# A change to a kernel

A Trainium2 kernel in Tile. Each change is traced through the code before it is run; then its result is given, and at the end why.

## The inputs

From the reference program:

~~~python
D_MODEL = 1024
BATCH = 1
SEQ = 512
DEPTH = 2
CHUNK = 64
Q_BLOCK = 128
PLE_DIM = 256
RMS_EPS = 1e-6
SB_HEADS = 8
SB_HEAD_DIM = 64
SB_WIDTH = SB_HEADS * SB_HEAD_DIM
DA_HEADS = 4
DA_HEAD_DIM = 64
DA_V_DIM = 2 * DA_HEAD_DIM
DA_QK_WIDTH = DA_HEADS * 2 * DA_HEAD_DIM
DA_WIDTH = DA_HEADS * DA_V_DIM
ROPE_THETA = 500000.0
ROPE_DIM = DA_HEAD_DIM // 4
N_GROUPS = 4
EXPERTS_PER_GROUP = 8
N_EXPERTS = N_GROUPS * EXPERTS_PER_GROUP
TOP_K = 2
EXPERT_HIDDEN = 256
MOE_BLOCK = 256
IN_SIZES = (SB_WIDTH, SB_WIDTH, SB_WIDTH, DA_QK_WIDTH, DA_QK_WIDTH, DA_WIDTH, D_MODEL, D_MODEL)
IN_WIDTH = sum(IN_SIZES)
IN_OFFSETS = tuple(int(o) for o in np.cumsum(IN_SIZES)[:-1])
DEPTH_2 = 1
EPS = 1e-6
D_FF = 2816
MLA_HEADS = 8
MLA_Q_RANK = 384
MLA_KV_RANK = 256
MLA_NOPE = 64
MLA_ROPE = 32
MLA_V = 64
MLA_THETA = 10000.0
MLA_WIDTH = MLA_HEADS * MLA_V
DIL_HEADS = 8
DIL_HEAD_DIM = 64
DIL_PATTERNS = ((128, 1), (512, 4), (2048, 16))
DIL_WIDTH = DIL_HEADS * DIL_HEAD_DIM
def setup_inputs(seed=0):
    out = dict(first_inputs(seed))
    for name, value in second_inputs(seed + 1).items():
        if name != "x":
            out[name + "_2"] = value
    return out
def setup_inputs(seed=0):
    import zlib
    import numpy as np
    out = dict(_drawn_inputs(seed))
    spreads = {}
    factors = {'b_router_group': 3.806, 'g_ple': 4.359, 'q_norm_g_2': 6.069, 'ffn2_post_g_2': 3.583}
    for name, (base, spread) in spreads.items():
        noise = np.random.default_rng([zlib.crc32(name.encode()), seed]).standard_normal(out[name].shape)
        drawn = base * np.exp(spread * noise) if base else spread * noise
        out[name] = __import__('jax').numpy.asarray(drawn.astype(out[name].dtype))
    for name, factor in factors.items():
        out[name] = (out[name] * factor).astype(out[name].dtype)
    return out
~~~

## The kernel

This version passes the check below. Parts that the changes do not touch are left out, as marked.

~~~python
import math
from contextlib import ExitStack
from itertools import chain
import ml_dtypes
import numpy as np
import concourse.bass as bass
from concourse import mybir
F = mybir.dt.float32
R = mybir.dt.float32r
BF = mybir.dt.bfloat16
I32 = mybir.dt.int32
U32 = mybir.dt.uint32
AF = mybir.ActivationFunctionType
ALU = mybir.AluOpType
AX = mybir.AxisListType
S = 512
NT = 4
D = 1024
KT = 8
DEPTH = 2
EPS = 1e-6
NE = 32
CAP = 64
ROUNDS = S // CAP
NRAW, NMORE = 3, 5
NSPLIT = 2
# ... lines 27 to 33 stand in the diff
    return (1.0 / (np.float32(theta) ** (np.arange(half, dtype=np.float32) / np.float32(half)))).astype(np.float32)
INV1 = (np.float32(500000.0) ** (-np.arange(0, 16, 2, dtype=np.float32) / np.float32(16))).astype(np.float32)
INV2 = _inv(500000.0, 8)
INVM = _inv(10000.0, 16)
def _cols(v):
    return np.ascontiguousarray(v.reshape(-1, 128).T)
def _stat(w, kt):
    m = w.shape[1] // 128
    return w.reshape(kt, 128, m, 128).transpose(2, 1, 0, 3).reshape(m, 128, kt * 128)
def _mov(w, kt):
    n = w.shape[1]
    return w.reshape(kt, 128, n).transpose(1, 0, 2).reshape(128, kt * n)
def _pair(a, b):
    return np.concatenate([a, b], axis=-1)
def constants():
# ... lines 49 to 51 left out
    k = np.concatenate([z(p == q), z(swap), z(p % 64 == q[:, :64]), np.broadcast_to(z(1 + np.arange(CAP)[None]), (128, CAP))], axis=1)
    tri = np.concatenate([-z(p >= q), z(p < q)], axis=1)
    r = np.arange(128)
    rot = r % 64 < 16
    cst = np.stack([np.where(rot, INV1[r % 8], 0), np.where(rot, INV2[r % 8], 0), rot * np.where(r % 16 < 8, -1.0, 1.0),
                    rot, ~rot, INVM[r % 16], np.where(r % 32 < 16, -1.0, 1.0)], axis=1)
    kb = np.concatenate([z(p == q), np.where(q <= p, NEGBIG, 0.0), np.where((p < 64) & (q >= 64), NEGBIG, 0.0)], axis=1)
    d = np.arange(S)[None] - np.arange(S)[:, None]
    cnt = sum((z((d % n == 0) & (np.abs(d) <= w // 2)) for w, n in ((128, 1), (512, 4), (2048, 16))), np.zeros((S, S)))
    tiles = lambda a: a.reshape(NT, 128, S).transpose(1, 0, 2)
    f = lambda a, dt=np.float32: np.ascontiguousarray(a.astype(dt))
    return {"k32": f(k), "tri": f(tri), "cst": f(cst), "kbf": f(kb, BF16), "cnt": f(tiles(cnt), BF16),
            "neg": f(tiles(np.where(cnt == 0, NEGBIG, 0.0)), BF16)}
def layouts(i):
# ... lines 66 to 71 left out
    vec, at = [], {}
    def col(name, v):
        c = _cols(v)
        at[name] = (sum(x.shape[1] for x in vec), c.shape[1])
        vec.append(c)
# ... lines 77 to 89 left out
    wi, br, wo, pg, pw, wr, ex = [], [], [], [], [], [], []
    two = lambda t: t.reshape(-1, 2, 128, t.shape[2]).transpose(0, 2, 1, 3).reshape(-1, 128, 2 * t.shape[2])
    for l in range(DEPTH):
# ... lines 93 to 109 left out
        gu = np.concatenate([i["w_exp_gate"][l].reshape(NE, KT, 128, 256), i["w_exp_up"][l].reshape(NE, KT, 128, 256)],
                            axis=3).transpose(0, 2, 1, 3).reshape(NE, 128, 4096)
        dn = i["w_exp_down"][l].reshape(NE, 2, 128, 1024).transpose(0, 2, 1, 3).reshape(NE, 128, 2048)
        ex.append(np.concatenate([gu, dn], axis=2).reshape(NE, 128, 3, 2048).transpose(0, 2, 1, 3))
# ... lines 114 to 132 left out
    o["m_ukv"] = f(np.concatenate([_stat(i[n + "_2"][0], 2).transpose(1, 0, 2).reshape(128, 1024) for n in ("w_uk", "w_uv")],
                                  axis=1))
# ... lines 135 to 140 left out
    live = [[g, n, 0] for g, n in parts]
# ... lines 142 to 148 left out
        self.pool, self.bufs = pool, bufs
    def tile(self, shape, dt, tag, name, bufs=1):
        return self.pool.tile(shape, dt, tag=tag, name=name, bufs=self.bufs.get(tag, bufs))
class Ahead:
    def __init__(self, b, gain=None, back=None):
        self.b, self.gain, self.back = b, gain, back
        self.xs, self.t = [], 0
    def tile(self, x, square=True, quick=False):
        b, nc, t = self.b, self.b.nc, self.t
        if self.gain is not None:
            g = b.g(self.gain)[:, t:t + 1]
            hi, lo = b.pair()
            if quick:
                nc.vector.tensor_scalar(hi, x, g, None, op0=ALU.mult)
            else:
                nc.scalar.activation(hi, x, AF.Copy, scale=g)
            nc.vector.scalar_tensor_tensor(lo, x, g, hi.bitcast(F), op0=ALU.mult, op1=ALU.subtract)
            self.xs.append((hi, lo))
        if self.back is not None:
            nc.sync.dma_start(self.back[:, t], x)
        self.t += 1
        if square:
            self.square(t, x)
    def square(self, t, x):
        b, nc = self.b, self.b.nc
        if t == 0:
            self.sum = b.kp.tile([128, S], F, tag="ssq", name=b.name("ssq"), bufs=1)
            nc.scalar.activation(self.sum, x, AF.Square)
        else:
            sq = b.kp.tile([128, S], F, tag="ta", name=b.name("sq"), bufs=2)
            nc.scalar.activation(sq, x, AF.Square)
            if t == KT - 1:
                self.sums = [self.sum, sq]
            else:
                nc.vector.tensor_add(self.sum, self.sum, sq)
    def rstd(self, **kw):
        return self.b.rstd(self.sums, D, **kw)
# ... lines 186 to 190 left out
    def tile(self, x, square=True, quick=False):
        self.b.nc.sync.dma_start(self.out[:, self.t], x)
        self.t += 1
class Build:
    def __init__(self, tc, I, at, taps=None):
        self.tc, self.nc, self.I, self.at, self.taps = tc, tc.nc, I, at, taps
        self.ctx = ExitStack()
        self.uid = 0
        self.cp = self.ctx.enter_context(tc.tile_pool(name="const", bufs=1))
        self.pp = self.ctx.enter_context(tc.tile_pool(name="psum", bufs=1, space=bass.MemoryType.PSUM))
        self.used = [0] * 8
        self.banks(acc=2, s=3, t=3)
        self.dp = self.ctx.enter_context(tc.tile_pool(name="dram", bufs=1, space=bass.MemoryType.DRAM))
        self.xp = self.ctx.enter_context(tc.tile_pool(name="acts", bufs=1))
        self.wp = self.ctx.enter_context(tc.tile_pool(name="weights", bufs=1))
        self.kp = self.ctx.enter_context(tc.tile_pool(name="work", bufs=1))
        self.more, self.turn = None, 0
        self.wide = False
        self.behind = None
        self.first, self.pieces = None, {}
        self.set_users, self.set_load = [], None
    def name(self, s):
        self.uid += 1
        return f"{s}_{self.uid}"
    def table(self, which):
        ins = self.nc.scalar.preload_act_table_set(which)
        for i in self.set_users:
            self.order(ins, i)
        if self.set_load is not None and not self.set_users:
            self.order(ins, self.set_load)
        self.set_users, self.set_load = [], ins
    def order(self, later, earlier):
        self.tc.add_manual_dep(later.ins, earlier.ins.name,
                               mybir.DependencyInfo(mybir.DependencyClass.NoSync, mybir.DependencyReason.DATA),
                               reason="table sets")
    def act(self, out, in_, func, **kw):
        ins = self.nc.scalar.activation(out, in_, func, **kw)
        self.order(ins, self.set_load)
        self.set_users.append(ins)
        return ins
# ... lines 231 to 233 left out
    def pool(self, ctx, name, side="left", **bufs):
        return Pool(ctx.enter_context(self.tc.tile_pool(name=self.name(name), bufs=1, side=side, reuse_waits="tile")), bufs)
    def xtile(self, name="x"):
        return self.xp.tile([128, S], F, tag="x", name=self.name(name), bufs=KT)
    def pair(self, name="xs"):
        return (self.xp.tile([128, S], R, tag="xh", name=self.name(name + "h"), bufs=KT),
                self.xp.tile([128, S], R, tag="xl", name=self.name(name + "l"), bufs=KT))
    def banks(self, **n):
        banks = iter(range(8))
        self.rings = {tag: [next(banks) for _ in range(k)] for tag, k in n.items()}
        self.rings.setdefault("t", self.rings["s"])
        self.rings["wide"] = self.rings["acc"] + self.rings["s"]
    def acc(self):
        return self.ps("wide" if self.wide else "acc")
    def ps(self, tag):
        bank = min(self.rings[tag], key=lambda i: self.used[i])
        self.used[bank] = max(self.used) + 1
        return self.pp.tile([128, 512], F, tag=f"bank{bank}", name=self.name(tag), bufs=1)
    def load(self, ap, ring=None):
# ... lines 253 to 270 stand in the diff
        src = raw[:, c0:c0 + n]
        self.nc.scalar.copy(hi[:, :n], src)
        (lo_eng or self.nc.vector).tensor_sub(lo[:, :n], src, hi[:, :n].bitcast(F))
        return hi, lo
    def split512(self, t):
        return [w[:, :512] for w in self.split(t, 0, 512)]
    def parts(self, src, hi, lo, hi_eng=None, lo_eng=None):
        if (hi_eng or self.nc.scalar) is self.nc.scalar:
            self.nc.scalar.copy(hi, src)
        else:
            hi_eng.tensor_copy(hi, src)
        (lo_eng or self.nc.vector).tensor_sub(lo, src, hi.bitcast(F))
    def mm3(self, out, wh, wl, xh, xl, first, last):
        mm = self.nc.tensor.matmul
        mm(out, wh, xh, start=first, stop=False)
        mm(out, wh, xl, start=False, stop=False)
        mm(out, wl, xh, start=False, stop=last)
    def constants(self):
        nc, cp = self.nc, self.cp
        T = lambda shape, dt, name: cp.tile(shape, dt, name=name)
        def ld(name, dt=F, once=False):
            ap = self.I[name]
            t = T(list(ap.shape), dt, "in_" + name) if not once else self.kp.tile([128, 512], F, tag="ta", name=name, bufs=2)
            t = t[:, :ap.shape[1]]
# ... lines 295 to 298 left out
        self.ident, self.swap, self.fold, self.slots = k[:, 0:128], k[:, 128:256], k[:, 256:320], k[:, 320:320 + CAP]
# ... lines 300 to 305 left out
        self.negtri, self.before = T([128, 128], R, "negtri"), T([128, 128], R, "before")
        self.identr = T([128, 128], R, "identr")
# ... lines 308 to 316 left out
        lam = self.kp.tile([128, 512], F, tag="ta", name="lam", bufs=2)
# ... lines 318 to 330 left out
    def angles(self, name, pos, inv, sign, rows, tile):
        nc = self.nc
        ang, ps = tile(F), tile(I32)
        nc.sync.dma_start(ps, self.I[pos])
        nc.vector.tensor_copy(ang, ps)
        col = lambda c: self.cst[:, c:c + 1]
        nc.vector.tensor_scalar(ang, ang, col(inv), None, op0=ALU.mult)
        co, si = tile(F), ps.bitcast(F)
        self.trig(ang, co, si, tile(F), tile(F))
        nc.vector.tensor_scalar(si, si, col(sign), None, op0=ALU.mult)
# ... lines 341 to 350 left out
    def trig(self, ang, co, si, k, r):
# ... lines 352 to 357 left out
        c2 = float(np.float32(np.round((2 * math.pi - c1) * 2.0 ** 21) / 2.0 ** 21))
# ... lines 359 to 362 left out
        pi = 3.1415925
# ... lines 364 to 378 left out
        nc.vector.tensor_scalar(i, m.bitcast(I32), 1, None, op0=ALU.arith_shift_right)
        V = nc.vector
# ... lines 381 to 387 left out
        V.scalar_tensor_tensor(y, a, 5.0, y, op0=ALU.add, op1=ALU.mult)
# ... lines 389 to 408 left out
        nc.scalar.activation(out, pb, AF.Copy, scale=scale)
        return out
    def dense(self, acc, raw, c0, kt, xs, k0=0, first=True, last=True):
        done = 0
        while done < kt:
            n = min(kt - done, 8)
            wh, wl = self.pieces.pop((id(raw), c0), None) or self.split(raw, c0 + done * 128, n * 128)
            for j in range(n):
                k = done + j
                xh, xl = xs[k0 + k]
                s = slice(j * 128, (j + 1) * 128)
                self.mm3(acc, wh[:, s], wl[:, s], xh, xl, first and k == 0, last and k == kt - 1)
            done += n
# ... lines 422 to 427 left out
    def to_tokens(self, acc, pool):
        nc = self.nc
        raw = pool.tile([128, 512], F, tag="tsp", name=self.name("raw2"), bufs=2)
        nc.scalar.copy(raw, acc)
        pt = self.ps("t")
# ... lines 433 to 445 left out
    def roped(self, acc, scale, rb, tab, pool, tag):
        nc = self.nc
        T = lambda t: pool.tile([128, 512], F, tag=t, name=self.name(t), bufs=3)
        f, c = T("tsp"), T("ta")
        nc.vector.scalar_tensor_tensor(f, acc, scale, rb, op0=ALU.mult, op1=ALU.mult)
# ... lines 451 to 459 left out
        self.parts(f, hi, lo, lo_eng=self.nc.gpsimd)
        return hi, lo
    def sticks(self, q, k, vs, m, pool, y):
        nc = self.nc
        mm = nc.tensor.matmul
# ... lines 465 to 467 left out
        rows = [slice(64 * h, 64 * h + 64) for h in heads]
        sps = {}
        for kts in ((3, 2), (1,), (0,)):
# ... lines 471 to 483 left out
            for h, z in enumerate(zs):
                ta = pool.tile([128, 512], F, tag="ta", name=self.name("ta"), bufs=2)[:, :w]
# ... lines 486 to 511 left out
    def differential(self, q, k, vs, lam, gs, pool, y):
        nc = self.nc
        mm = nc.tensor.matmul
        (qh, ql), (kh, kl) = q, k
        at = [pool.tile([128, 512], F, tag="u", name=self.name("at"), bufs=12) for _ in range(NT)]
        for qts in ((0, 1), (2,), (3,)):
# ... lines 518 to 521 left out
            ss = [self.ps("s")[:, :w] for _ in range(2)]
# ... lines 523 to 531 left out
            st = pool.tile([128, 3, len(qts), 2], F, tag=f"dst{len(qts)}", name=self.name("dst"), bufs=2)
            es = []
            for j, s in enumerate(ss):
                e = pool.tile([128, 512], F, tag="ta", name=self.name("ta"), bufs=2)
# ... lines 536 to 542 left out
            pt = self.ps("t")
# ... lines 544 to 558 left out
        of = pool.tile([128, 512], F, tag="tw", name=self.name("tw"), bufs=2)
        nc.scalar.copy(of, o)
        sq = pool.tile([128, 512], F, tag="ta", name=self.name("ta"), bufs=2)
# ... lines 562 to 564 left out
        nc.vector.scalar_tensor_tensor(y, of, gs, rb, op0=ALU.mult, op1=ALU.mult)
    def merge(self, ya, yb, back, pool, gates, branches, tile_of, rb, bias=None):
# ... lines 567 to 572 left out
                hi = yp.tile([128, S], R, tag="yh", name=self.name("yh"), bufs=8)
                lo = yp.tile([128, S], R, tag="yl", name=self.name("yl"), bufs=8)
# ... lines 575 to 601 left out
    def mixer1(self, l, pre, back):
        nc, tc = self.nc, self.tc
        with ExitStack() as c0:
          with ExitStack() as c:
            pool = self.pool(c, "mix", ta=3, tsp=3, tw=3, **{f"sp{i}{k}": 2 for i in "hl" for k in range(3)})
            W = self.I["w_in"][l]
            xs = pre.xs
# ... lines 609 to 615 left out
            def values(c0, vs):
                vs += [U() for _ in range(NT)]
                for m in range(4):
                    if m % 2 == 0:
                        raw = self.load(W[c0 + m // 2])
                    pt = self.to_tokens(tile_of(raw, m % 2), pool)
                    for t in range(NT):
                        nc.scalar.activation(vs[t][:, m * 128:(m + 1) * 128], pt[:, t * 128:(t + 1) * 128], AF.Copy,
                                             scale=r[:, t:t + 1])
# ... lines 625 to 635 left out
            gs = pool.tile([128, 1], F, tag="gs", name=self.name("gs"), bufs=1)
# ... lines 637 to 657 left out
            for m in range(4):
                ms = slice(m * 128, (m + 1) * 128)
                parts = [(self.sticks(*qks[m], va, m, pool, ya[m]), 3)]
# ... lines 661 to 663 left out
                weave(*parts)
          self.banks(acc=2, s=3, t=3)
          with ExitStack() as c:
            pool = self.pool(c, "br")
            x, merged = self.merge(ya, yb, back, pool, lambda m: self.load(W[12 + m]), lambda m: self.load(self.I["w_br"][l, m]),
                                   tile_of, rb)
            nxt = self.before_experts(l)
            for m in range(KT):
                if m % 2 == 0:
                    raw = self.load(self.I["w_o"][l, m // 2])
                acc = self.acc()
                self.dense(acc, raw, (m % 2) * 1024, KT, merged)
                nc.vector.tensor_add(x[m], acc, x[m])
                nxt.tile(x[m])
            self.wide = False
        return x, nxt
    def before_experts(self, l):
        nc = self.nc
        V = nc.vector
        self.ct, self.ce = ExitStack(), ExitStack()
        self.behind = None
        tok = self.pool(self.ct, "tok", "right")
        early = self.pool(self.ce, "early", "right")
        B = lambda shape, dt, tag, bufs=1: early.tile(shape, dt, tag=tag, name=self.name(tag), bufs=bufs)
        wf = B([128, KT, 36], F, "wf")
        nc.sync.dma_start(wf.rearrange("p k n -> p (k n)"), self.I["w_rt"][l])
        wr = B([128, KT, 128], R, "wr")
        nc.gpsimd.memset(wr.bitcast(F), 0.0)
        V.tensor_copy(wr[:, :, 0:36], wf)
        V.tensor_sub(wr[:, :, 36:72], wf, wr[:, :, 0:36].bitcast(F))
        fold36 = B([128, 36], F, "fold36")
# ... lines 695 to 721 stand in the diff
        order = lambda: tc.manual_schedule(engines={ET.PE, ET.Activation, ET.DVE})
        chunk = lambda e, q: ahead.pop(0) if ahead else self.load(W[l, e, q])
        raws, parts = {}, {}
        def split(e, n, lo_eng=None):
            if n % 2 == 0:
                raws[e, n // 2] = chunk(e, n // 2)
# ... lines 728 to 734 stand in the diff
        turns = {}
        def other(pool, shape, dt, tag):
            turns[tag] = 1 - turns.get(tag, 1)
            return pool(shape, dt, f"{tag}{turns[tag]}")
        def gather(n, rk):
            oh = other(P, [128, NT, GR, CAP], R, "oh")[:, :, :n]
            for t in range(NT):
                V.tensor_tensor(oh[:, t], self.slots[:, None, :].to_broadcast([128, n, CAP]),
                                rk[:, t, :, None].to_broadcast([128, n, CAP]), op=ALU.is_equal)
            tags.reverse()
            xe = [self.xp.tile([128, GR, 128], R, tag=tags[0], name=self.name("xe"), bufs=KT)[:, :n] for k in range(KT)]
            rs = other(P, [128, GR, CAP], F, "rs")[:, :n]
            def steps():
                w = n * CAP
                for k in range(KT):
                    pg = self.ps("t")
                    ks = slice(k * 128, (k + 1) * 128)
                    for i, hx in enumerate(self.rows):
                        for t in range(NT):
                            mm(pg[:, i * w:(i + 1) * w], hx[:, t, ks], oh[:, t].rearrange("p e s -> p (e s)"),
                               start=(i == 0 and t == 0), stop=(i == 1 and t == NT - 1), skip_group_check=True)
                    src = pg[:, 0:2 * w].rearrange("p (i e s) -> p e i s", i=2, e=n)
# ... lines 757 to 759 left out
                    else:
                        nc.scalar.copy(dst, src)
                    yield
                pr = self.ps("t")
                for i in range(2):
                    for t in range(NT):
                        mm(pr[:, 0:n * CAP], rr[:, t, i:i + 1].to_broadcast([128, 128]), oh[:, t].rearrange("p e s -> p (e s)"),
                           start=(i + t == 0), stop=(i == 1 and t == NT - 1))
                nc.scalar.copy(rs.rearrange("p e s -> p (e s)"), pr[:, 0:n * CAP])
                yield
            return oh, xe, rs, steps()
        def hidden(xe, weights, out):
            acc = self.ps("acc")
            for k in range(KT):
                wh, wl = weights(k)
                mm(acc, xe(k), wh, start=(k == 0), stop=False)
                mm(acc, xe(k), wl, start=False, stop=(k == KT - 1))
                if k % 2:
                    yield
# ... lines 779 to 785 stand in the diff
            hid = X([128, 4, CAP], F, "hid", 2)
            V.tensor_tensor(hid, pf[:, 0:4 * CAP].rearrange("p (j s) -> p j s", j=4), rs[:, None, :].to_broadcast([128, 4, CAP]),
                            op=ALU.mult)
            act(hid[:, 0:2], hid[:, 0:2], AF.Silu)
            V.tensor_mul(hid[:, 0:2], hid[:, 0:2], hid[:, 2:4])
            yield
            ps = self.ps("s")
            for j in range(2):
                ws = [weights(j, i) for i in range(2)]
# ... lines 795 to 811 stand in the diff
                                             in_=y, in_offset=None, bounds_check=2 * S - 1, oob_is_err=False)
            for o in scat:
                tc.declare_no_dep(s.ins, o.ins, reason="each slot has a row of its own")
            scat.append(s)
        cm = ExitStack()
        cm.enter_context(order())
        with ExitStack() as c2:
# ... lines 819 to 825 stand in the diff
                mm(pl, wr[:, t], xs[t][1], start=False, stop=(t == KT - 1))
            def early():
                for t in range(KT - 2):
                    router(t)
            r = pre.rstd(between=early, cols=128)
            router(KT - 2)
            router(KT - 1)
            def to_rows():
                for k in range(KT):
                    for part, dst in zip(xs[k], self.rows):
                        pk = self.ps("s")
                        for t in range(NT):
                            ts = slice(t * 128, (t + 1) * 128)
                            mm(pk[:, ts], part[:, ts], self.identr, start=True, stop=True)
                        nc.scalar.copy(dst[:, :, k * 128:(k + 1) * 128], pk.rearrange("p (t f) -> p t f", f=128))
                        yield
            some = to_rows()
            lf = T([128, S], F, "lf")
            nc.scalar.copy(lf, pl)
            for _ in range(NPRE):
                next(some)
            pt = self.ps("t")
            for t in range(NT):
                mm(pt[:, t * 36:(t + 1) * 36], lf[0:72, t * 128:(t + 1) * 128], fold36[0:72], start=True, stop=True)
            for _ in range(2 * KT - NPRE - NPOST):
                next(some)
            L = T([128, NT, 36], F, "L")
            V.tensor_tensor(L, pt[:, 0:NT * 36].rearrange("p (t e) -> p t e", t=NT), r[:, :, None].to_broadcast([128, NT, 36]),
                            op=ALU.mult)
            V.tensor_tensor(L, L, self.brt[:, None, l * 36:(l + 1) * 36].to_broadcast([128, NT, 36]), op=ALU.add)
# ... lines 856 to 860 left out
            st = P([128, 8, NT], F, "st")
            cur = lambda a, n: a[:, :, None].to_broadcast([128, NT, n])
            row = lambda a: a[:, None, :].to_broadcast([128, NT, a.shape[-1]])
            def first(src, n, ra, mx, tag):
                V.tensor_reduce(mx, src, axis=AX.X, op=ALU.max)
                o = T([128, NT, n], F, tag)
                V.tensor_tensor(o, src, cur(mx, n), op=ALU.is_equal)
                V.tensor_mul(o, o, row(ra))
                V.tensor_reduce(st[:, 7], o, axis=AX.X, op=ALU.max)
                V.tensor_tensor(o, o, cur(st[:, 7], n), op=ALU.is_equal)
                return o
            sg = first(G, 4, ramp[:, 0:4], st[:, 0], "sg")
            V.tensor_scalar(sg, sg, -NEGBIG, NEGBIG, op0=ALU.mult, op1=ALU.add)
            em = T([128, NT, 32], F, "em")
            V.tensor_tensor(em.rearrange("p t (g e) -> p t g e", g=4), E.rearrange("p t (g e) -> p t g e", g=4),
                            sg[:, :, :, None].to_broadcast([128, NT, 4, 8]), op=ALU.add)
            s1 = first(em, 32, ramp[:, 4:36], st[:, 2], "s1")
            em2 = T([128, NT, 32], F, "em2")
            V.scalar_tensor_tensor(em2, s1, 3 * NEGBIG, em, op0=ALU.mult, op1=ALU.add)
            s2 = first(em2, 32, ramp[:, 4:36], st[:, 3], "s2")
            ar = P([128, NT, 32], R, "ar")
            V.tensor_add(ar, s1, s2)
            a = ar.bitcast(F)
            pr = self.ps("t")
            flat = lambda v: v.rearrange("p t e -> p (t e)")
            mm(pr[:, 0:128], self.before, flat(ar), start=True, stop=False, skip_group_check=True)
            for j in range(NT - 1):
                n = NT - 1 - j
                mm(pr[:, (j + 1) * 32:128].rearrange("p (t e) -> p t e", e=32), self.onesr,
                   ar[:, j:j + 1, :].to_broadcast([128, n, 32]), start=False, stop=(j == NT - 2), skip_group_check=True)
            split(0, 0, nc.gpsimd)
            rank = P([128, NT, 32], F, "rank")
            V.scalar_tensor_tensor(flat(rank), pr[:, 0:128], 1.0, flat(a), op0=ALU.add, op1=ALU.mult)
# ... lines 894 to 900 stand in the diff
            V.tensor_copy(rr[:, :, 0], r)
            V.tensor_sub(rr[:, :, 1], r, rr[:, :, 0].bitcast(F))
# ... lines 903 to 913 stand in the diff
        over = X([128, 1], I32, "over")
        def most():
            pt = self.ps("t")
            for j in range(NT):
                mm(pt[:, 0:32], self.onesr, ar[:, j], start=(j == 0), stop=(j == NT - 1))
            mx = X([128, 1], F, "most")
            V.tensor_reduce(mx, pt[:, 0:32], axis=AX.X, op=ALU.max)
            V.tensor_copy(over, mx)
        def further():
# ... lines 923 to 929 stand in the diff
                    V.tensor_scalar(rk2, rk2, float(-CAP), None, op0=ALU.add)
# ... lines 931 to 941 stand in the diff
                                nc.sync.dma_start(t, W[l, bass.ds(e, 1), q, :, i * 512:i * 512 + 512].rearrange("o p n -> (o p) n"))
                                return t
# ... lines 944 to 950 stand in the diff
                                out=rows, out_offset=bass.IndirectOffsetOnAxis(ap=idx[0:CAP, :1], axis=0),
                                in_=y[0:CAP], in_offset=None, bounds_check=2 * S - 1, oob_is_err=False)
# ... lines 953 to 975 stand in the diff
                    for _ in range(3):
                        next(first)
                    next(front)
                    split(e, 2)
                    next(first)
                    next(first)
                    next(front)
                    split(e, 3)
                    next(first)
                    next(first)
# ... lines 986 to 992 stand in the diff
                        nxt = gather(GR, rank[:, :, e0 + GR:e0 + 2 * GR])
                    next(front)
                    next(front)
                    step((0, 0, 2, 1)[i] if late else 1)
# ... lines 997 to 1004 stand in the diff
                for _ in front:
                    pass
                if e + 1 < e1:
                    split(e + 1, 1)
                if not (late and e == e0):
                    step((0, 3, 1, 2)[i] if late else (1, 1, 1, 2)[i])
# ... lines 1011 to 1022 stand in the diff
        last = run(range(0, MID), start)
# ... lines 1024 to 1063 stand in the diff
        g = pool.tile([128, S], F, tag="tg", name=self.name("tg"), bufs=4)
        self.nc.vector.tensor_mul(g, acc, rb)
        if bias is None:
            self.act(g, g, AF.Sigmoid)
        else:
            self.act(g, g, AF.Sigmoid, bias=bias)
        return g
    def embedding(self, l, tag):
        T = lambda dt: self.xp.tile([128, S], dt, tag=tag, name=self.name("pe"), bufs=KT)
        self.emb = []
        for t in range(2):
            f, hi, lo = T(F), T(R), T(R)
# ... lines 1076 to 1094 stand in the diff
            pool = self.pool(c, "ple")
            rb = self.spread(pre.rstd())
            self.table("sigmoid_and_others")
            self.wide = True
# ... lines 1099 to 1105 stand in the diff
                nc.vector.tensor_add(x[m], x[m], g)
                nxt.tile(x[m])
            self.wide = False
    def final_norm(self, x, pre, nxt):
        rb = self.spread(pre.rstd())
        g = self.g("g_final")
        for t in range(KT):
            self.nc.vector.scalar_tensor_tensor(x[t], x[t], g[:, t:t + 1], rb, op0=ALU.mult, op1=ALU.mult)
            nxt.tile(x[t])
    def post_norm(self, x, f, pre, gname, half, nxt):
        nc = self.nc
        rb = self.spread(pre.rstd(), scale=0.5 if half else 1.0)
        g = self.g(gname)
        for t in range(KT):
            nc.vector.scalar_tensor_tensor(f[t], f[t], g[:, t:t + 1], rb, op0=ALU.mult, op1=ALU.mult)
            (nc.gpsimd if t % 2 == 0 and t else nc.vector).tensor_add(x[t], x[t], f[t])
            nxt.tile(x[t], False, t < 2)
        for t in range(KT):
            nxt.square(t, x[t])
    def ffn(self, x, n, pre, nxt):
        nc = self.nc
        V = nc.vector
        NH = 22
        with ExitStack() as c:
            pool = self.pool(c, "ffn")
            xs = pre.xs
            rb = self.spread(pre.rstd())
            self.table("silu_and_others")
# ... lines 1134 to 1143 left out
                a = self.kp.tile([128, S], F, tag="ta", name=self.name("a"), bufs=2)
# ... lines 1145 to 1155 left out
            fs, sums = [], Ahead(self)
# ... lines 1157 to 1167 left out
    def softmax_pair(self, q, k, rows, vs, m, scale, pool, y, cnt=None, neg=None):
        nc = self.nc
        V = nc.vector
        mm = nc.tensor.matmul
        T = lambda shape, tag, bufs: pool.tile(shape, F, tag=tag, name=self.name(tag), bufs=bufs)
        heads = range(2)
        o = self.ps("o")
        for qt in range(NT):
# ... lines 1176 to 1179 left out
            ss = [self.ps("s") for _ in heads]
# ... lines 1181 to 1186 left out
            for h, s in enumerate(ss):
                st = T([128, 4], "sst", 4)
# ... lines 1189 to 1202 left out
                pt = self.ps("t")
# ... lines 1204 to 1214 left out
    def mixer2(self, pre, back, nxt):
        nc, tc = self.nc, self.tc
        V = nc.vector
        with ExitStack() as c0:
          xs = pre.xs
          with ExitStack() as c:
# ... lines 1221 to 1224 left out
            T = lambda shape, dt, tag, bufs: pool.tile(shape, dt, tag=tag, name=self.name(tag), bufs=bufs)
# ... lines 1226 to 1356 left out
            for m in range(4):
                parts = [heads2(m)]
# ... lines 1359 to 1362 left out
          with ExitStack() as c:
# ... lines 1364 to 1366 left out
            fs, sums = [], Ahead(self)
# ... lines 1368 to 1379 left out
def program(tc, I, O, at, taps=None, stop=None):
    b = Build(tc, I, at, taps)
    nc = tc.nc
    with b.ctx:
# ... lines 1384 to 1393 left out
        back = I["xT"]
        def begin(pre):
            for t in range(KT):
                pre.tile(x[t], False)
# ... lines 1398 to 1400 left out
        def second(x, pre):
            back = b.kept()
            nxt = Ahead(b, "mix_pre_g", back)
            b.ffn(x, "ffn1", pre, nxt)
            pre = Ahead(b, "ffn2_pre_g")
            x = b.mixer2(nxt, back, pre)
            b.ffn(x, "ffn2", pre, Store(b, O["out"]))
        if stop is None:
            pre = begin(Ahead(b, "g_mix0"))
            for l in range(DEPTH):
                x, pre = b.mixer1(l, pre, back)
                back = b.kept() if l + 1 < DEPTH else None
                nxt = Ahead(b, f"g_mix{l + 1}", back) if l + 1 < DEPTH else Ahead(b)
                b.moe(l, x, pre, nxt)
                pre = nxt
            nxt = Ahead(b, "ffn1_pre_g")
            b.final_norm(x, pre, nxt)
            second(x, nxt)
        elif stop == "mix":
            x, _ = b.mixer1(0, begin(Ahead(b, "g_mix0")), back)
# ... lines 1421 to 1432 left out
    lay, at = layouts({k: np.asarray(v) for k, v in inputs.items()})
    nc = bacc.Bacc("TRN2", target_bir_lowering=False, num_devices=1)
    I = {k: nc.dram_tensor(f"in_{k}_dram", v.shape, mybir.dt.from_np(v.dtype), kind="ExternalInput").ap()
         for k, v in lay.items()}
# ... lines 1437 to 1442 left out
~~~

## The check

Each version is built for the chip and then run in the instruction-level simulator with its race detector on. The run must end, and the outputs must be finite and agree with the reference within bounds. A version can fail by a data race, a semaphore race, a deadlock, NaN or inf, wrong values, a read of memory that it has not written, or a refusal by the build. The simulator fills memory that was never written with NaN and refuses most reads of bytes that still belong to an earlier tile. Tile gives a tile its slot at its first write; tiles of one tag take their slots in the order in which the code first writes them, while other ready work may be reordered; a deadlock over slots is found when the kernel is built. The race detector takes semaphore waits and drains, with what follows from them, as order. Queue order serves between TensorE's matmuls and transposes, except in the row-tile case below; on another engine it does not order a compute instruction's write after an earlier compute instruction's read, whatever the distance. It also counts as data races, when nothing orders them, two engines on one PSUM bank and 32-partition quadrant, reads included; two matmuls from different row tiles of one tiling mode into one bank and quadrant; and two Pool instructions in which different Q7 cores both read or both write the same 16 partitions, the cores being counted from each operand's start partition. A wait on an engine's compute instruction covers its earlier compute instructions. Most reads of SBUF or PSUM bytes last written under another tensor's name are refused, padding included.

## Change 1, to the kernel above

~~~diff
--- before.py
+++ after.py
@@ -27,7 +27,7 @@
 MID = 24
 NPOST = 2
 NPRE = 3
-AHEAD = 2
+NEMB = 3
 NEGBIG = -1e30
 BF16 = ml_dtypes.bfloat16
 def _inv(theta, half):
@@ -253,18 +253,19 @@
         if self.first is not None:
             t, self.first = self.first, None
             return t
-        if ring is None and self.more is not None:
-            self.turn = (self.turn + 1) % (NRAW + NMORE)
-        if ring == "more" or (ring is None and self.more is not None and self.turn >= NRAW):
-            t = self.more.tile([128, 2048], F, tag="more", name=self.name("more"), bufs=NMORE)
-        else:
-            t = self.wp.tile([128, 2048], F, tag="raw", name=self.name("raw"), bufs=NRAW)
+        t = self.buffer(F, ring)
         n = ap.shape[-1]
         dma = self.nc.sync.dma_start(t[:, :n], ap)
         if self.behind is not None:
             self.tc.add_manual_dep(dma.ins, self.behind.name, mybir.DependencyInfo(
                 mybir.DependencyClass.NoSync, mybir.DependencyReason.DATA), reason="behind the experts' results")
         return t
+    def buffer(self, dt, ring=None):
+        if ring is None and self.more is not None:
+            self.turn = (self.turn + 1) % (NRAW + NMORE)
+        if ring == "more" or (ring is None and self.more is not None and self.turn >= NRAW):
+            return self.more.tile([128, 2048], dt, tag="more", name=self.name("more"), bufs=NMORE)
+        return self.wp.tile([128, 2048], dt, tag="raw", name=self.name("raw"), bufs=NRAW)
     def split(self, raw, c0, n, lo_eng=None):
         hi = self.wp.tile([128, 1024], R, tag="whi", name=self.name("whi"), bufs=NSPLIT)
         lo = self.wp.tile([128, 1024], R, tag="wlo", name=self.name("wlo"), bufs=NSPLIT)
@@ -695,27 +696,30 @@
         V.tensor_add(fold36, self.ident[:, 0:36], self.ident[:, 36:72])
         self.router = wr, fold36
         self.rows = [tok.tile([128, NT, D], R, tag=tag, name=self.name(tag)) for tag in ("hth", "htl")]
+        self.out = self.dp.tile([2 * S, D], F, name=self.name("rows"))
+        zero = self.rows[0].bitcast(F)[:, 0:1]
+        nc.gpsimd.memset(zero, 0.0)
+        for i in range(4):
+            nc.sync.dma_start(self.out[i * 256:(i + 1) * 256].rearrange("(n p) d -> p n d", p=128),
+                              zero.to_broadcast([128, 2, D]))
         return Ahead(self, f"g_ffn{l}")
     def moe(self, l, x, pre, nxt):
         with ExitStack() as c:
             self.more = self.pool(c, "more")
             self.turn = NRAW - 1
-            with ExitStack() as c2:
-                gates, rows = self.experts(l, pre, c2)
-            emb = self.embed(l, c)
-            pre = Ahead(self, f"g_ple{l}")
-            self.combine(x, gates, rows, pre)
+            xs, pre = pre, Ahead(self, f"g_ple{l}")
+            emb = self.experts(l, x, xs, pre, c)
             self.ple(l, x, emb, pre, nxt)
             self.more = None
         return x
-    def experts(self, l, pre, c):
+    def experts(self, l, x, pre, ple, cl):
         nc, tc = self.nc, self.tc
         mm = nc.tensor.matmul
         V = nc.vector
         W = self.I["w_ex"]
+        c = ExitStack()
         pool = self.pool(c, "plan")
         P = lambda shape, dt, tag, bufs=1: pool.tile(shape, dt, tag=tag, name=self.name(tag), bufs=bufs)
-        gates = self.kp.tile([128, 2, NT], F, tag="gates", name=self.name("gates"), bufs=1)
         wr, fold36 = self.router
         xs = pre.xs
         ET = mybir.EngineType
@@ -728,7 +732,7 @@
                 if n == 2:
                     raws[e, 2] = chunk(e, 2)
             parts[e, n] = self.split(raws[e, n // 2], n % 2 * 1024, 1024, lo_eng)
-        rows = self.dp.tile([2 * S, D], F, name=self.name("rows"))
+        rows = self.out
         scat = []
         GR = 4
         tags = ["xh", "xl"]
@@ -779,7 +783,7 @@
             gu = X([128, 512], F, "gu", 2)
             nc.scalar.copy(gu, acc)
             out.append(gu)
-        def result(gu, rs, weights, y, act):
+        def result(gu, rs, gs, weights, y, act):
             pf = self.ps("t")
             for j in range(4):
                 mm(pf[:, j * CAP:(j + 1) * CAP], gu[:, j * 128:(j + 1) * 128], self.fold, start=True, stop=True)
@@ -795,17 +799,20 @@
                 for i in range(2):
                     mm(ps[i * CAP:(i + 1) * CAP], hid[:, j], ws[i], start=(j == 0), stop=(j == 1), skip_group_check=True)
             yield
-            nc.scalar.copy(y[:, 0:512], ps[0:CAP])
-            V.tensor_copy(y[:, 512:1024], ps[CAP:2 * CAP])
+            nc.scalar.activation(y[:, 0:512], ps[0:CAP], AF.Copy, scale=gs[0:CAP])
+            V.tensor_scalar(y[:, 512:1024], ps[CAP:2 * CAP], gs[CAP:2 * CAP], None, op0=ALU.mult)
         def places(oh, i, col, n):
             pi = self.ps("t")
             for t in range(NT):
-                mm(pi[:, 0:2], oh[:, t, i:i + 2].rearrange("p e s -> p (e s)"), col(t), start=(t == 0), stop=(t == NT - 1))
-            idx = X([128, 1], I32, "idx", 3)
+                mm(pi[:, 0:6], oh[:, t, i:i + 2].rearrange("p e s -> p (e s)"), col(t).rearrange("p e i -> p (e i)"),
+                   start=(t == 0), stop=(t == NT - 1))
+            idx, gs = X([128, 1], I32, "idx", 3), X([128, 2], F, "gs", 2)
             for j in range(n):
                 ss = slice(j * CAP, (j + 1) * CAP)
-                V.tensor_scalar(idx[ss], pi[ss, j:j + 1], -1.0, 4096.0, op0=ALU.mult, op1=ALU.add)
-            return idx
+                for h in range(2):
+                    V.tensor_reduce(gs[h * CAP:(h + 1) * CAP, j:j + 1], pi[ss, 3 * j + 1:3 * j + 3], axis=AX.X, op=ALU.add)
+                V.tensor_scalar(idx[ss], pi[ss, 3 * j:3 * j + 1], -1.0, 4096.0, op0=ALU.mult, op1=ALU.add)
+            return idx, gs
         def scatter(y, idx):
             n = y.shape[0]
             s = nc.gpsimd.indirect_dma_start(out=rows, out_offset=bass.IndirectOffsetOnAxis(ap=idx[0:n, :1], axis=0),
@@ -819,7 +826,7 @@
             late = self.pool(c2, "late")
             T = lambda shape, dt, tag, bufs=1: late.tile(shape, dt, tag=tag, name=self.name(tag), bufs=bufs)
             ahead = [self.load(W[l, i // 3, i % 3], "more" if i < NMORE else "raw") for i in range(NMORE + NRAW)]
-            self.table("silu_and_others")
+            self.table("natural_log_exp_and_others")
             pl = self.ps("acc")
             def router(t):
                 mm(pl, wr[:, t], xs[t][0], start=(t == 0), stop=False)
@@ -894,7 +901,7 @@
             nxt = gather(GR, rank[:, :, 0:GR])
             for _ in some:
                 pass
-            ge = P([128, NT, 4], F, "ge")
+            ge = T([128, NT, 4], F, "ge")
             V.tensor_tensor(ge, G, cur(st[:, 0], 4), op=ALU.subtract)
             V.tensor_sub(st[:, 4], st[:, 3], st[:, 2])
             rr = P([128, NT, 2], R, "rr")
@@ -903,11 +910,23 @@
             base = T([128, NT], F, "base")
             nc.gpsimd.iota(base, pattern=[[-256, NT]], base=4096, channel_multiplier=-2, allow_small_or_imprecise_dtypes=True)
             V.tensor_tensor(em, a, cur(base, 32), op=ALU.mult)
-            dest = P([128, NT, 32], R, "dest")
-            V.tensor_sub(dest, em, s2)
+            give = P([128, NT, 32, 3], R, "give")
+            V.tensor_sub(give[:, :, :, 0], em, s2)
             split(0, 1)
             start = nxt[3]
             next(start)
+            self.act(ge, ge, AF.Exp)
+            self.act(st[:, 4], st[:, 4], AF.Exp)
+            self.table("silu_and_others")
+            V.tensor_reduce(st[:, 1], ge, axis=AX.X, op=ALU.add)
+            V.scalar_tensor_tensor(st[:, 5], st[:, 4], 1.0, st[:, 1], op0=ALU.add, op1=ALU.mult)
+            V.reciprocal(st[:, 5], st[:, 5])
+            V.tensor_mul(st[:, 6], st[:, 5], st[:, 4])
+            V.tensor_tensor(s1, s1, cur(st[:, 5], 32), op=ALU.mult)
+            V.tensor_tensor(s2, s2, cur(st[:, 6], 32), op=ALU.mult)
+            V.tensor_add(s1, s1, s2)
+            V.tensor_copy(give[:, :, :, 1], s1)
+            V.tensor_sub(give[:, :, :, 2], s1, give[:, :, :, 1].bitcast(F))
         self.ce.close()
         exp = self.pool(c, "exp")
         X = lambda shape, dt, tag, bufs=1: exp.tile(shape, dt, tag=tag, name=self.name(tag), bufs=bufs)
@@ -923,7 +942,7 @@
             v = nc.values_load(over[0:1, 0:1], min_val=0, max_val=S)
             with tc.If(v > CAP):
                 rk2 = X([128, NT, NE], F, "rk2")
-                rc, dc = X([128, NT, 2], F, "rc"), X([128, NT, 2], R, "dc")
+                rc, dc = X([128, NT, 2], F, "rc"), X([128, NT, 2, 3], R, "dc")
                 nc.gpsimd.memset(rc, -1.0)
                 V.tensor_copy(rk2, rank)
                 with tc.For_i(1, ROUNDS, 1) as rnd:
@@ -931,11 +950,11 @@
                     with tc.If(v > rnd * CAP):
                         with tc.For_i(0, NE, 1) as e:
                             V.tensor_copy(rc[:, :, 0:1], rk2[:, :, bass.ds(e, 1)])
-                            V.tensor_copy(dc, dest[:, :, bass.ds(e, 1)].bitcast(F).to_broadcast([128, NT, 2]))
+                            V.tensor_copy(dc, give[:, :, bass.ds(e, 1), :].bitcast(F).to_broadcast([128, NT, 2, 3]))
                             oh, xe, rs, steps = gather(2, rc)
                             for _ in steps:
                                 pass
-                            idx = places(oh, 0, lambda t: dc[:, t], 1)
+                            idx, gs = places(oh, 0, lambda t: dc[:, t], 1)
                             y = other(X, [128, D], F, "y")
                             def piece(q, i):
                                 t = self.kp.tile([128, S], F, tag="ta", name=self.name("piece"), bufs=2)
@@ -944,7 +963,7 @@
                             out = []
                             for _ in hidden(lambda k: xe[k][:, 0], lambda k: self.split512(piece(k // 4, k % 4)), out):
                                 pass
-                            for _ in result(out[0], rs[:, 0], lambda j, i: piece(2, 2 * j + i), y[0:CAP],
+                            for _ in result(out[0], rs[:, 0], gs[:, 0:1], lambda j, i: piece(2, 2 * j + i), y[0:CAP],
                                             nc.scalar.activation):
                                 pass
                             nc.gpsimd.indirect_dma_start(
@@ -953,23 +972,45 @@
                 tags.reverse()
                 for t in ("oh", "rs", "y"):
                     turns[t] = 1 - turns[t]
+        who, rest = [], []
+        def kept(oh):
+            self.ct.close()
+            last = self.pool(cl, "last", "right")
+            self.last = lambda shape, tag, dt=F, bufs=1: last.tile(shape, dt, tag=tag, name=self.name(tag), bufs=bufs)
+            for i in range(0, GR, 2):
+                po = self.ps("t")
+                for t in range(NT):
+                    mm(po[:, t * 128:(t + 1) * 128], oh[:, t, i:i + 2].rearrange("p e s -> p (e s)"), self.identr,
+                       start=True, stop=True)
+                w = self.last([128, S], "who", R, 2)
+                nc.scalar.copy(w, po)
+                who.append(w)
+        def end(y):
+            buf = self.buffer(R)
+            for i in range(2):
+                fs = slice(i * 512, i * 512 + 512)
+                self.parts(y[:, fs], buf[:, fs], buf[:, 1024 + i * 512:1536 + i * 512])
+            rest.append((buf[:, 0:1024], buf[:, 1024:2048], who[len(rest)]))
         def run(experts, first, y=None, idx=None):
             nonlocal nxt
             out, back = [], iter(())
             e0, e1 = experts.start, experts.stop
             for e in experts:
                 i = e % GR
+                ending = e + GR >= NE
                 if i == 0:
                     oh, xe, rs, _ = nxt
                     late = e0 == e and first
                     nxt = None
                     if not late:
                         nxt = gather(GR, rank[:, :, e + GR:e + 2 * GR]) if e + GR < NE else None
-                    if e + GR >= NE:
+                    if ending:
                         self.embedding(l, tags[1])
                 def step(n=1):
                     for _ in range(n if nxt else 0):
                         next(nxt[3], None)
+                def where():
+                    return places(oh, i, lambda t: give[:, t, e:e + 2], 2)
                 front = hidden(lambda k: xe[k][:, i], lambda k: [w[:, k % 2 * 512:k % 2 * 512 + 512] for w in parts[e, k // 2]], out)
                 done = None
                 if late and e == e0:
@@ -986,7 +1027,9 @@
                 else:
                     if e % 2 == 0:
                         done = y, idx
-                        idx = places(oh, i, lambda t: dest[:, t, e:e + 2], 2)
+                        idx, gs = where()
+                        if e == NE - GR:
+                            kept(oh)
                         y = other(X, [128, D], F, "y")
                     split(e, 2)
                     if late and i == 1:
@@ -997,8 +1040,10 @@
                     split(e, 3)
                     for _ in back:
                         pass
-                    if done:
+                    if done and e <= NE - GR:
                         scatter(*done)
+                    elif done:
+                        end(done[0])
                 next(front)
                 if e + 1 < e1:
                     split(e + 1, 0)
@@ -1011,12 +1056,18 @@
                 else:
                     next(first)
                     y = other(X, [128, D], F, "y")
-                back = result(out.pop(), rs[:, i], lambda j, i, e=e: raws[e, 2][:, j * 1024 + i * 512:j * 1024 + i * 512 + 512],
+                    idx, gs = where()
+                if e > NE - GR:
+                    next(fill, None)
+                back = result(out.pop(), rs[:, i], gs[:, i % 2:i % 2 + 1],
+                              lambda j, i, e=e: raws[e, 2][:, j * 1024 + i * 512:j * 1024 + i * 512 + 512],
                               y[i % 2 * CAP:i % 2 * CAP + CAP], self.act)
                 next(back)
                 if late and e == e0:
-                    idx = places(oh, i, lambda t: dest[:, t, e:e + 2], 2)
                     most()
+            if e1 == NE:
+                next(fill, None)
+                next(fill, None)
             for _ in back:
                 pass
             return y, idx
@@ -1024,40 +1075,40 @@
         cm.close()
         ahead = [self.load(W[l, MID + i // 3, i % 3]) for i in range(NRAW + NMORE)]
         further()
+        emb = []
+        fill = self.embed(l, emb, cl)
         with order():
             split(MID, 0)
             split(MID, 1)
-            scatter(*run(range(MID, NE), None, *last))
-        self.table("natural_log_exp_and_others")
-        self.act(ge, ge, AF.Exp)
-        V.tensor_reduce(st[:, 1], ge, axis=AX.X, op=ALU.add)
-        self.act(st[:, 4], st[:, 4], AF.Exp)
-        V.scalar_tensor_tensor(st[:, 5], st[:, 4], 1.0, st[:, 1], op0=ALU.add, op1=ALU.mult)
-        V.reciprocal(gates[:, 0], st[:, 5])
-        V.tensor_mul(gates[:, 1], gates[:, 0], st[:, 4])
-        self.ct.close()
-        return gates, rows
-    def combine(self, x, gates, rows, nxt):
-        nc = self.nc
-        with ExitStack() as c:
-            pool = self.pool(c, "comb")
+            y, _ = run(range(MID, NE), None, *last)
+            end(y)
+            c.close()
+            dma = None
             for t in range(NT):
-                yt = pool.tile([128, 2, D], F, tag="yt", name=self.name("yt"), bufs=NT)
+                yt = self.last([128, 2, D], "yt", F, 3)
                 dma = nc.sync.dma_start(yt, rows[t * 256:(t + 1) * 256].rearrange("(p k) d -> p k d", k=2))
                 for half in range(2):
                     a, b = (yt[:, i, half * 512:half * 512 + 512] for i in range(2))
-                    nc.scalar.activation(a, a, AF.Copy, scale=gates[:, 0, t:t + 1])
-                    nc.vector.scalar_tensor_tensor(b, b, gates[:, 1, t:t + 1], a, op0=ALU.mult, op1=ALU.add)
+                    nc.gpsimd.tensor_add(a, a, b)
                     pt = self.ps("s")
                     for j in range(4):
-                        nc.tensor.transpose(pt[:, j * 128:(j + 1) * 128], b[:, j * 128:(j + 1) * 128], self.ident)
+                        nc.tensor.transpose(pt[:, j * 128:(j + 1) * 128], a[:, j * 128:(j + 1) * 128], self.ident)
                     for j in range(4):
                         xt = x[half * 4 + j][:, t * 128:(t + 1) * 128]
-                        nc.vector.tensor_add(xt, pt[:, j * 128:(j + 1) * 128], xt)
-                    if t == NT - 1:
-                        for j in range(4):
-                            nxt.tile(x[half * 4 + j])
-        self.behind = dma.ins
+                        V.tensor_add(xt, pt[:, j * 128:(j + 1) * 128], xt)
+            self.behind = dma.ins
+            for j in range(KT):
+                js = slice(j * 128, (j + 1) * 128)
+                acc = self.ps("s")
+                for i, (yh, yl, w) in enumerate(rest):
+                    mm(acc, yh[:, js], w, start=(i == 0), stop=False)
+                    mm(acc, yl[:, js], w, start=False, stop=(i == 1))
+                next(fill, None)
+                V.tensor_add(x[j], acc, x[j])
+                ple.tile(x[j])
+            for _ in fill:
+                pass
+        return emb
     def kept(self):
         return self.dp.tile([128, KT, S], F, name=self.name("back"))
     def sigmoid_of(self, acc, rb, pool, bias=None):
@@ -1076,19 +1127,25 @@
             self.nc.sync.dma_start(f, self.I["pT"][l, :, t])
             self.parts(f, hi, lo)
             self.emb.append((hi, lo))
-    def embed(self, l, c):
-        nc = self.nc
-        pool = self.pool(c, "emb", "right")
+    def embed(self, l, emb, c):
+        nc = self.nc
         pw = self.load(self.I["w_pw"][l])
-        emb = []
+        pool = None
         for m in range(KT):
-            acc = self.acc()
-            self.dense(acc, pw, m * 256, 2, self.emb)
-            e = pool.tile([128, S], F, tag="emb", name=self.name("emb"), bufs=KT)
+            acc = self.ps("acc")
+            wh, wl = self.split(pw, m * 256, 256)
+            for k in range(2):
+                self.mm3(acc, wh[:, k * 128:(k + 1) * 128], wl[:, k * 128:(k + 1) * 128], *self.emb[k], k == 0, k == 1)
+                if k == 0:
+                    yield
+            if m < NEMB:
+                e = self.last([128, S], "emb", F, NEMB)
+            else:
+                pool = pool or self.pool(c, "emb")
+                e = pool.tile([128, S], F, tag="emb", name=self.name("emb"), bufs=KT - NEMB)
             nc.scalar.copy(e, acc)
             emb.append(e)
-        self.ahead = [self.load(self.I["w_pg"][l, m]) for m in range(AHEAD)]
-        return emb
+            yield
     def ple(self, l, x, emb, pre, nxt):
         nc = self.nc
         with ExitStack() as c:
@@ -1099,7 +1156,7 @@
             for m in range(KT):
                 acc = self.acc()
                 if m % 2 == 0:
-                    pg = self.ahead.pop(0) if self.ahead else self.load(self.I["w_pg"][l, m // 2])
+                    pg = self.load(self.I["w_pg"][l, m // 2])
                 self.dense(acc, pg, (m % 2) * 1024, KT, pre.xs)
                 g = self.sigmoid_of(acc, rb, pool)
                 nc.vector.tensor_mul(g, g, emb[m])
~~~

### Trace

1. The diff, hunk by hunk.
 - `AHEAD` becomes `NEMB = 3`.
 - `load` is split into `load` and `buffer` (tags "raw" with 3 slots, "more" with 5).
 - `before_experts` makes `self.out` [1024,1024] in DRAM and fills it with zeros through a column of `rows[0]`.
 - `moe` and `experts` are merged with `combine`; `c` is now a local ExitStack and `cl` the outer one.
 - `result` scales by `gs`; `places` yields `idx` and `gs` from a 6-column matmul.
 - The Exp gates move into the routing block; `dest` becomes `give` [128,4,32,3].
 - `further` uses `dc` [128,4,2,3].
 - `kept` closes `ct`, opens pool "last" and makes "who" tiles; `end` puts y hi/lo into a raw/more buffer.
 - `run` calls `where`, `kept`, `end` and `next(fill, None)`.
 - The tail combines by adding row pairs, then adds the last four experts by matmul on `who`.
 - `embed` becomes a generator using `self.split` (tags whi/wlo) and `ps("acc")`.
 - `ple` loads its own w_pg.

2. Zero fill. `nc.gpsimd.memset(zero, 0.0)` writes column 0 of `rows[0]`, under that tile's name. Four DMAs read it, each into 256 rows of `self.out`. The later `nc.scalar.copy(dst[:, :, ...])` overwrites it, and Tile tracks that write after read. Scatters to `rows = self.out` are writes after these writes of one DRAM tile, so they are tracked as well. Rows owned by experts 28–31 stay zero and are finite when `yt` reads them. This closes.

3. `places`. `mm(pi[:, 0:6], ...)` has moving `give[:, t, e:e+2]`, 2×3 = 6 columns. Column 3j is the destination, and 3j+1 and 3j+2 are the gate hi and lo. For j=0 and 1, `tensor_reduce` writes both 64-row halves of column j of `gs`, so `gs[:, i%2:i%2+1]` is fully written before `result` reads it. In `further`, n=1 and only column 0 is written and read. All are VectorE or ScalarE reads of PSUM, one PSUM input each. This closes.

4. Gates. `give[:, :, :, 0]` is taken from `em - s2` before s2 is scaled. Then gate0 = 1/((1+e4)·sum), gate1 = gate0·e4, and s1+s2 holds the gates at the chosen experts. The formula equals the removed one. The Exp calls sit between the two `self.table` calls, and Silu comes only afterwards, in `run` through `self.act`. This closes.

5. Pools. Does `self.ct.close()` at e=28 lose `self.rows` too early? Group 28–31 is gathered during e=24..27: 9 steps are needed (8 for k, 1 for `rs`), and the steps given are 4×1 plus 1+1+1+2 = 9. Nothing of the gather remains at e=28. `early` on the right was closed before. Does `self.pool(c, "emb")` open on the left while "plan" and "exp" are open? The pool is opened at m=3, which is the eighth `next(fill)`. Calls before `c.close()`: e=29, 30, 31 and two at `e1 == NE`, five in all. It opens after the close. This closes.

6. Raw/more ring. The sequence near the end is: chunk (30,0), pw, (30,1), (30,2), endA, (31,0), (31,1), (31,2), endB, then four w_pg. The counter `turn` has 8 values. w_pg 0 gets the turn of pw, and so its tag "more"; the readers of pw are all issued before `ple`. The fourth gets the turn of endA, which is also finished by then. No cycle here.

7. The whi/wlo ring. `NSPLIT = 2`, so `split` has two slots per tag. `embed` now calls `self.split(pw, m * 256, 256)`. What holds the slots at that moment? The order in one trip of `run`, for e=29 (i=1, e1=32):
 - `split(e, 2)`: (29,2) waits for the readers of (29,0); then `next(front)` twice, whose matmuls read (29,0) and (29,1) and need nothing later, so it flows.
 - `split(e, 3)`: (29,3) takes the slot of (29,1).
 - `next(front)` reads (29,2); `split(e + 1, 0)` puts (30,0) in that slot.
 - `for _ in front` reads (29,3) and copies acc to gu; `split(e + 1, 1)` puts (30,1) in that slot.
 - `if e > NE - GR: next(fill, None)`: 29 > 28, so this is the first `next` of the generator. It loads pw, takes `ps("acc")`, calls `split` and issues the `mm3` for k=0 before its first `yield`.

8. Who frees a slot for that fifth split? The slots hold (30,0) and (30,1). Their only readers are the matmuls of `hidden(lambda k: ... parts[e, k // 2])` with e=30, and `front` for e=30 is created in the next trip. So `nc.scalar.copy(hi[:, :n], src)` for pw must wait for PE matmuls that the code writes after the `mm3` of pw.

9. Could PE run the e=30 matmuls first? The whole second run stands under `with order():`, that is `tc.manual_schedule(engines={ET.PE, ET.Activation, ET.DVE})`, which keeps those three engines in the written order. PE then stands at pw's `mm3`, which needs wh from ScalarE. ScalarE stands at pw's copy, which needs the release of (30,0). That release needs PE matmuls behind the `mm3`. Writes of one tag also keep the written order, so no later split goes around it. The cycle closes: PE → ACT → slot → PE.

10. Do other lines break it? `split(e, 2)` in the old flow has the same third allocation, but PE's next matmuls there read the older parts and not the new one, so it drains. The second `next(fill)` at e=30 issues k=1 and the copy of acc to its emb tile, and no `split`. The third, at e=31, has no e+1 split outstanding. The one bad trip is e=29, and it occurs in straight code on every schedule. The acc banks do not matter: hidden(29) is already copied to gu.

11. Remaining places. `end` writes both halves of `buf` by `parts` before `mm(acc, yh...)`. `who` is copied from `po` after four transposing matmuls into the [4×128] columns. The Pool `tensor_add(a, a, b)` reads and writes SBUF only. No earlier failure is found there.

12. Forecast: the certain fault is the slot cycle on whi/wlo at e=29, to be met when the slots are allocated at the build. The other places close on the printed lines. A deadlock is expected; the doubt lies in how strictly the manual schedule holds PE to the written order.

Verdict before the run: it deadlocks (chance of passing: 12 in 100).

### Result

The version deadlocked.

~~~text
DeadlockException: Deadlock detected!
Tile whi_1556_6980 (needed by I-6982, InstTensorCopy from kernel.py::273) is waiting for a slot of tag 'whi' of pool 'weights' (bufs=2); all of that tag's slots are held by whi_1549_6963, whi_1552_6973.
Tile yt_1611_7225 (needed by I-7226, InstDMACopy from kernel.py::1089) is waiting for a slot of tag 'yt' of pool 'last_1518' (bufs=3); all of that tag's slots are held by yt_1602_7159, yt_1605_7181, yt_1608_7203.
If the tiles on a line above must be live at the same time, raise bufs= for their tag or give some of them another tag.
  line 1495, in kernel: with tile.TileContext(nc) as tc:
~~~

## Trying a fix

Steps 7 to 9 found it: whi_1556 is pw's split, whi_1549 and whi_1552 are (30,0) and (30,1); yt_1611 only queues behind. Start `fill` at e=31. Likewise, `ple.tile(x[4])` needs slots `self.emb` holds until the sixteenth `next(fill)`: advance it three per trip.

~~~diff
--- before.py
+++ after.py
@@ -1058,5 +1058,5 @@
                     y = other(X, [128, D], F, "y")
                     idx, gs = where()
-                if e > NE - GR:
+                if e + 1 == NE:
                     next(fill, None)
                 back = result(out.pop(), rs[:, i], gs[:, i % 2:i % 2 + 1],
@@ -1104,5 +1104,6 @@
                     mm(acc, yh[:, js], w, start=(i == 0), stop=False)
                     mm(acc, yl[:, js], w, start=False, stop=(i == 1))
-                next(fill, None)
+                for _ in range(3):
+                    next(fill, None)
                 V.tensor_add(x[j], acc, x[j])
                 ple.tile(x[j])
~~~

At e=31 no split for a next expert is outstanding, so both slots drain through matmuls already written. Three steps before the closing loop and fifteen by j=4 make eighteen, above sixteen, so the embedding's four tiles are free before the fifth pair. The pool "emb" still opens after `c.close()`. Loading pw later shifts the raw/more rotation, where no cycle appears. SBUF space and left-out lines remain the doubt, the smaller weight. Chance of passing: 75 in 100.

The patched version passed the check.

The pass confirms that starting `fill` at e=31 removes the whi/wlo cycle, though not on a chip, where the patched version was not run. The patch cures the fault and keeps the change, but gives up the embedding work placed at e=29 and e=30 and loads pw later. The three steps per trip were not tested alone; without them the count is eight of sixteen before `ple.tile(x[4])`. The try's "until the sixteenth `next(fill)`" holds only for `self.emb[1]`: the tiles of `self.emb[0]` are last read in the fifteenth call, which already frees a slot for `ple.tile(x[4])`. Eighteen calls cover both.

## Why change 1 failed

The check's rule decides: tiles of one tag are first written in written order; and a slot returns only when all accessors of its tile, writers as well as readers, finish. Under `order()` a reader written later on PE cannot go first. Before the change, `embed` ran `dense` after the experts, outside `order()`, and all its matmuls were written before `combine` called `nxt.tile`, so neither the whi/wlo nor the xh/xl slots could close a cycle.

On a chip. The build stops while the instructions are being ordered, so no program exists and nothing reaches a chip.

The trace in hindsight. The forecast was right, and by the real cause. Step 2 is overstated: "Rows owned by experts 28–31 stay zero" holds only for their first `CAP` slots, since `further` loops over all `NE` experts and scatters later rounds; the rows are finite either way. Steps 1 and 2 also misread the source of the zeros: `rows[0]` is `[128, NT, D]`, so `rows[0].bitcast(F)[:, 0:1]` is its whole first block of `D` elements per partition and not a single column. Step 8's "only readers" leaves out the `tensor_sub` in `split`, which also reads `hi`; it is written before the wait, so the cycle stands. Step 12's "The other places close on the printed lines" is too strong: no step looked at the xh/xl slots that `self.emb` still holds when `ple.tile(x[4])` is written, where only ten of sixteen parts of `fill` stand before it. That is likely a second cycle, which no run showed by itself.

The counts in steps 5, 6 and 10 agree on recount: 9 gather steps, 5 calls of `fill` before `c.close()`, w_pg 0 on pw's turn. The patched version makes three calls before the close and allocates pw after (31,2), so w_pg 0 no longer has pw's turn there. The deadlock settles the doubt in step 12: the manual schedule holds PE to the written order. The lines of steps 2 to 4 and 11 passed unchanged in the patched version.

To carry over. When work such as a generator's steps is interleaved into manually ordered code, count at each step which slots of every shared tag are held by tiles whose readers are written later, and compare with `bufs`. A full tag alone is no fault: as at `split(e, 2)`, the wait drains if those readers can run without the new tile. It deadlocks where an engine held to the written order must first do work that needs the new tile.
